# A change to a kernel

A Trainium2 kernel in raw Bass. Each change is traced through the code before it is run; then its result is given, and at the end why.

## The inputs

From the reference program:

~~~python
D_MODEL = 1024
BATCH = 1
SEQ = 256
DEPTH = 1
CHUNK = 64
N_MEM = 256
BRANCH_WIDTH = 512
N_BRANCH = 3
HEAD_DIM = 64
FOX_HEADS = BRANCH_WIDTH // HEAD_DIM
CONV_K = 3
CONV_GROUPS = 8
XA_HEADS = 4
XA_HEAD_DIM = BRANCH_WIDTH // XA_HEADS
Q_BLOCK = 128
N_EXPERTS = 32
TOP_K = 4
D_FF = D_MODEL
SWIGLU_ALPHA = 1.702
SWIGLU_LIMIT = 7.0
NORM_EPS = 1e-5
QK_EPS = 1e-6
PROJ_SPLITS = (BRANCH_WIDTH, BRANCH_WIDTH, BRANCH_WIDTH, FOX_HEADS,
               BRANCH_WIDTH, BRANCH_WIDTH, BRANCH_WIDTH, BRANCH_WIDTH, N_BRANCH * D_MODEL)
PROJ_COLS = 7 * BRANCH_WIDTH + FOX_HEADS + N_BRANCH * D_MODEL
kernel_name = 'hybrid_fox_shortconv_memxattn_moe'
_drawn_inputs = setup_inputs
def setup_inputs(seed: int = 0) -> dict:
    key = jax.random.key(seed)
    ks = jax.random.split(key, 24)
    L = DEPTH
    f32 = jnp.float32
    def nrm(k, shape, scale):
        return jax.random.normal(k, shape, f32) * scale
    return {
        'x': nrm(ks[0], (BATCH, SEQ, D_MODEL), 1.0),
        'mem': nrm(ks[1], (BATCH, N_MEM, D_MODEL), 1.0),
        'norm1_g': 1.0 + nrm(ks[2], (L, D_MODEL), 0.02),
        'w_in': nrm(ks[3], (L, D_MODEL, PROJ_COLS), D_MODEL ** -0.5),
        'b_forget': 3.0 + nrm(ks[4], (L, FOX_HEADS), 0.5),
        'b_gate': nrm(ks[5], (L, N_BRANCH, D_MODEL), 0.1),
        'fox_q_g': 1.0 + nrm(ks[6], (L, HEAD_DIM), 0.02),
        'fox_k_g': 1.0 + nrm(ks[7], (L, HEAD_DIM), 0.02),
        'conv_w': nrm(ks[8], (L, CONV_K, BRANCH_WIDTH), CONV_K ** -0.5),
        'mem_norm_g': 1.0 + nrm(ks[9], (L, D_MODEL), 0.02),
        'w_mem_kv': nrm(ks[10], (L, D_MODEL, 2 * BRANCH_WIDTH), D_MODEL ** -0.5),
        'xa_q_g': 1.0 + nrm(ks[11], (L, XA_HEAD_DIM), 0.02),
        'xa_k_g': 1.0 + nrm(ks[12], (L, XA_HEAD_DIM), 0.02),
        'w_branch': nrm(ks[13], (L, N_BRANCH, BRANCH_WIDTH, D_MODEL), BRANCH_WIDTH ** -0.5),
        'w_out': nrm(ks[14], (L, D_MODEL, D_MODEL), D_MODEL ** -0.5),
        'norm2_g': 1.0 + nrm(ks[15], (L, D_MODEL), 0.02),
        'w_router': nrm(ks[16], (L, D_MODEL, N_EXPERTS), D_MODEL ** -0.5),
        'b_router': nrm(ks[17], (L, N_EXPERTS), 0.01),
        'w_up': nrm(ks[18], (L, N_EXPERTS, D_MODEL, 2 * D_FF), D_MODEL ** -0.5),
        'b_up': nrm(ks[19], (L, N_EXPERTS, 2 * D_FF), 0.01),
        'w_down': nrm(ks[20], (L, N_EXPERTS, D_FF, D_MODEL), D_FF ** -0.5),
        'b_down': nrm(ks[21], (L, N_EXPERTS, D_MODEL), 0.01),
    }
def setup_inputs(seed=0):
    import zlib
    import numpy as np
    out = dict(_drawn_inputs(seed))
    spreads = {}
    factors = {'fox_q_g': 3.649,
     'fox_k_g': 14.236,
     'mem_norm_g': 4.431,
     'xa_q_g': 6.778,
     'xa_k_g': 5.674,
     'b_router': 9.037,
     'b_up': 24.32,
     'b_down': 28.024,
     'norm2_g': 3.4}
    for name, (base, spread) in spreads.items():
        noise = np.random.default_rng([zlib.crc32(name.encode()), seed]).standard_normal(out[name].shape)
        drawn = base * np.exp(spread * noise) if base else spread * noise
        out[name] = __import__('jax').numpy.asarray(drawn.astype(out[name].dtype))
    for name, factor in factors.items():
        out[name] = (out[name] * factor).astype(out[name].dtype)
    return out
~~~

## The kernel

This version passes the check below. Parts that the changes do not touch are left out, as marked.

~~~python
from contextlib import ExitStack
import concourse.bass as bass
from concourse import mybir
F32 = mybir.dt.float32
F32R = mybir.dt.float32r
BF16 = mybir.dt.bfloat16
I32 = mybir.dt.int32
U32 = mybir.dt.uint32
ALU = mybir.AluOpType
ACT = mybir.ActivationFunctionType
AX = mybir.AxisListType.X
P = 128
SEQ = 256
NT = SEQ // P
D = 1024
KD = D // P
W = 512
KB = W // P
FOX_H, FOX_D = 8, 64
MEM_H, MEM_D = 4, 128
NEXP, TOPK, FF = 32, 4, 1024
NORM_EPS, QK_EPS = 1e-5, 1e-6
ALPHA, LIMIT = 1.702, 7.0
SLOTS = 64
EXTRA = (SEQ * TOPK - 1) // SLOTS
EXTRA_COLS = EXTRA + 1
TABLE = NEXP + EXTRA_COLS + 4
UP_ROWS, DOWN_ROWS = 2, 4
# ... lines 29 to 35 stand in the diff
C_G2_UP = 41
NCOLS = 49
R_NEG, R_POS, R_END = 64, 96, 104
STAT = [0, 2, 4, 20, 36, 44, 52, 56]
def blocks_and_pieces():
    blocks = [("q",), ("k",), ("v",), ("mk",), ("mv",), ("xq",), ("cu",), ("cc",), ("cb",)]
    for branch in (1, 2, 0):
        for half in range(2):
# ... lines 44 to 50 left out
BLOCKS, PIECES = blocks_and_pieces()
NP = len(PIECES)
BLOCK_NO = {b: n for n, b in enumerate(BLOCKS)}
LAST_PIECE = {}
# ... lines 55 to 75 left out
JOBS = auxiliary_jobs()
# ... lines 77 to 86 left out
class Region:
    def __init__(self, nc, start, end):
        self.nc, self.at, self.end = nc, start, end
    def place(self, name, shape, dt):
        size = BYTES[dt]
        for n in shape[1:]:
            size *= n
        tile = self.nc.alloc_sbuf_tensor_at(name, shape, dt, offset=self.at)
        self.at += -(-size // 32) * 32
        assert self.at <= self.end, (name, self.at, self.end)
        return tile
def jobs_at(step):
    return [(n, kind, arg) for n, (s, kind, arg) in enumerate(JOBS) if s == step]
def hybrid_block(nc, x_d, mem_d, w_in, w_kv, w_branch, w_out, w_up, w_down,
                 cols_d, spread_d, wf_d, wr_d, b_gate, b_up, b_down, out):
    ctx = ExitStack()
    with ctx:
        def sb(name, shape, dt, where=None):
            return (where or always).place(name, shape, dt)
        def sem(name):
            return ctx.enter_context(nc.semaphore(name))
        base, top = -(-nc.sbuf_base // 32) * 32, nc.sbuf_base + nc.sbuf_bytes_remaining
        slot_bytes = UP_ROWS * 2 * FF * 4
        always = Region(nc, base, top)
        ident = sb("ident", [P, P], F32)
        x1 = sb("x1", [P, NT, D], F32)
        cols = sb("cols", [P, NCOLS], F32)
# ... lines 114 to 121 stand in the diff
        bias_down = sb("bias_down", [96, D], BF16)
        ident_rep = sb("ident_rep", [P, NEXP], BF16)
# ... lines 124 to 127 left out
        pick = sb("pick", [P, NT, SLOTS], F32)
        meta = sb("meta", [1, EXTRA_COLS + 1], I32)
        bias_sel = sb("bias_sel", [96, SLOTS], BF16)
        comb_tab = sb("comb_tab", [P, NT, TABLE], F32)
# ... lines 132 to 163 left out
        def halves_of(slot):
            first = start_ring + slot * slot_bytes
            return Region(nc, first, first + slot_bytes // 2), Region(nc, first + slot_bytes // 2, first + slot_bytes)
        raw, w_lo = [], []
        second_half = []
        for i in range(4):
            lower, upper = halves_of(6 + i)
            at = lower.at
# ... lines 172 to 177 left out
        w_hi = [sb(f"w_hi{i}", [P, KB, W], F32R, second_half[2 + i]) for i in range(2)]
# ... lines 179 to 196 left out
        end_gate = f.at
# ... lines 198 to 200 left out
        pos_tab = sb("pos_tab", [P, NT, TABLE], F32, f)
        exp_sel = sb("exp_sel", [P, TABLE], F32, f)
        slot_w = sb("slot_w", [P, 1], F32, f)
        m = Region(nc, start_m, start_gate)
        xgT = sb("xgT", [P, KD, SLOTS], F32, m)
# ... lines 206 to 212 left out
        m = Region(nc, start_gate, end_gate)
        glu = sb("glu", [P, W], F32, m)
# ... lines 215 to 222 stand in the diff
        t = Region(nc, start_y_lo, end_y_lo)
        logits = sb("logits", [P, NT, NEXP], F32, t)
        top_v = sb("top_v", [P, NT, 8], F32, t)
        others = sb("others", [P, NT, NEXP], F32, t)
        top_den = sb("top_den", [P, NT, 2], F32, t)
# ... lines 228 to 243 stand in the diff
        brow_loaded = sem("brow_loaded")
        brow_used = sem("brow_used")
# ... lines 246 to 255 left out
        half_used = sem("half_used")
# ... lines 257 to 260 left out
        aux_free = [sem(f"aux_free{b}") for b in range(4)]
# ... lines 262 to 269 left out
        prob_ready = sem("prob_ready")
        conv_y = sem("conv_y")
# ... lines 272 to 277 stand in the diff
        dve_step = sem("dve_step")
        wr_loaded = sem("wr_loaded")
        x1T_ready = sem("x1T_ready")
        wr_scaled = sem("wr_scaled")
        x1T_act = sem("x1T_act")
        x1T_dve = sem("x1T_dve")
        logit_parts = sem("logit_parts")
# ... lines 285 to 287 left out
        top_ready = sem("top_ready")
# ... lines 289 to 291 left out
        extra_ready = sem("extra_ready")
        first_ready = sem("first_ready")
        table_ready = sem("table_ready")
        list_ready = sem("list_ready")
        list_read = sem("list_read")
        xtab_ready = sem("xtab_ready")
        meta_ready = sem("meta_ready")
        slot_loaded = [sem(f"slot_loaded{s}") for s in range(RING)]
        slot_used = [sem(f"slot_used{s}") for s in range(RING)]
        pick_ready = sem("pick_ready")
# ... lines 302 to 307 stand in the diff
        xg_turned = sem("xg_turned")
        xg_ready = sem("xg_ready")
# ... lines 310 to 328 left out
        def block_done(eng, b):
            eng.wait_ge(half_used, 2 * LAST_PIECE[b] + 2)
# ... lines 331 to 347 left out
        def piece_source(p):
            block, half = PIECES[p]
            kind = block[0]
            rows = slice(half * KB * P, (half + 1) * KB * P)
# ... lines 352 to 448 left out
            def chained(ins):
                steps[0] += 1
                ins.then_inc(pool_step, 1)
                pool.wait_ge(pool_step, steps[0])
# ... lines 453 to 552 left out
        def _(act):
# ... lines 554 to 685 left out
            for step in range(0, NP):
                if step == 0:
# ... lines 688 to 693 left out
                    nc.scalar.activation(wf_hi[:], wf[:], ACT.Copy).then_inc(wf_hi_done, 1)
# ... lines 695 to 711 left out
                if step in bias_steps:
# ... lines 713 to 719 stand in the diff
                    act.wait_ge(x1T_ready, 1)
# ... lines 721 to 734 stand in the diff
            def item(n):
                nc.scalar.activation(ms[:, 0:1], minus_half[:, 0:1], ACT.Sigmoid)
                act.wait_ge(glu_ready, n)
                nc.scalar.activation(sig[:], glu[:], ACT.Sigmoid, scale=ALPHA).then_inc(sig_ready, 1)
                copy_gathered(n + 1)
                act.wait_ge(aT_done, n)
                nc.scalar.activation(aT[:].rearrange("p k s -> p (k s)"), bank_t[:], ACT.Copy).then_inc(aT_ready, 1)
                act.wait_ge(pickT_ready, n)
                act.wait_ge(y_done, n)
                nc.scalar.activation(y_hi[:], bank_cy[:], ACT.Copy, scale=slot_w[:, 0:1]).then_inc(y_hi_ready, 1)
            with act.Fori(1, NEXP + 1) as n:
                item(n)
            act.wait_ge(meta_ready, 1)
# ... lines 748 to 752 left out
        def _(dve):
            steps = [0]
            def chained(ins):
                steps[0] += 1
                ins.then_inc(dve_step, 1)
                dve.wait_ge(dve_step, steps[0])
            def plain_f32(ap):
                return ap.bitcast(F32)
            def split_lo(p, halves=(0, 1)):
                for h in halves:
                    s = 2 * p + h
                    dve.wait_ge(hi_done, s + 1)
                    nc.vector.tensor_tensor(w_lo[p % 4][:, 2 * h:2 * h + 2], raw[p % 4][:, 2 * h:2 * h + 2],
                                            plain_f32(w_hi[p % 2][:, 2 * h:2 * h + 2]), ALU.subtract).then_inc(lo_done, 1)
# ... lines 767 to 867 left out
            def finish_block(b):
# ... lines 869 to 895 left out
                elif kind == "cb":
# ... lines 897 to 904 left out
                    nc.vector.tensor_tensor(yT_lo[1][:], conv_out[:], plain_f32(yT_hi[1][:]),
                                            ALU.subtract).then_inc(block_free[n % 2], 1)
                elif kind == "proj":
                    g = (n - BLOCK_NO[("proj", 1, 0)]) // 2
                    half = slice(b[2] * W, (b[2] + 1) * W)
# ... lines 910 to 923 left out
                elif kind == "out":
                    half = slice(b[1] * W, (b[1] + 1) * W)
# ... lines 926 to 934 stand in the diff
                nc.vector.tensor_scalar(xs[:, t], x1[:, t], rstd[:, STAT[0] + t:STAT[0] + t + 1], None, ALU.mult).then_inc(xs_ready, 1)
# ... lines 936 to 940 left out
            nc.vector.tensor_tensor(wf_lo[:], wf[:], plain_f32(wf_hi[:]), ALU.subtract).then_inc(wf_lo_done, 1)
            for step in range(0, NP):
# ... lines 943 to 946 left out
                done = [b for b in BLOCKS if LAST_PIECE[b] == step - 1]
# ... lines 948 to 962 left out
                if step == 0:
                    dve.wait_ge(rstd_ready, 2)
                    dve.wait_ge(aux_ready, JOB["hT", 3] + 1)
                    for t in range(NT):
                        nc.vector.tensor_scalar(xs[:, t], mem_sb[:, t], rstd[:, STAT[1] + t:STAT[1] + t + 1], None,
                                                ALU.mult).then_inc(xs_ready, 1)
# ... lines 969 to 976 stand in the diff
            dve.wait_ge(logits_ready, 1)
            for t in range(NT):
                ins = nc.vector.scalar_tensor_tensor(logits[:, t], bank_glu[:, t * NEXP:(t + 1) * NEXP],
                                                     rstd[:, STAT[6] + t:STAT[6] + t + 1], spread[:], ALU.mult, ALU.add)
            chained(ins)
# ... lines 982 to 988 stand in the diff
                                              imm_value=-HUGE)
            chained(ins)
            nc.vector.tensor_scalar(chosen3[:, :, 0], others[:], -HUGE, None, ALU.is_equal).then_inc(chosen_ready, 1)
            dve.wait_ge(chosen_ready, 1)
# ... lines 993 to 998 stand in the diff
            dve.wait_ge(chosen_ready, 3)
# ... lines 1000 to 1008 stand in the diff
                                                  ALU.is_equal, ALU.mult)
                ins.then_inc(pick_ready, 1)
# ... lines 1011 to 1015 left out
            def build_bias_sel(col):
                nc.vector.tensor_scalar(bias_sel[:], ones_bf[0:96, 0:SLOTS], exp_sel[0:96, col], None,
                                        ALU.mult).then_inc(bias_sel_ready, 1)
            def move_gathered(n):
                dve.wait_ge(xg_turned, n - 1)
                order = "p (h q) -> p q h"
                gain = cols[:, C_G2_UP:C_G2_UP + KD].rearrange(order, h=2).unsqueeze(3)
                nc.vector.tensor_tensor(xgT[:].rearrange("p (h q) s -> p q h s", h=2),
                                        bank_glu[:].rearrange("p (q h s) -> p q h s", q=KD // 2, h=2),
                                        gain.to_broadcast([P, KD // 2, 2, SLOTS]), ALU.mult).then_inc(xg_ready, 1)
            def move_pair(pair):
                dve.wait_ge(pair_gathered, pair + 1)
                k = slice(2 * pair, 2 * pair + 2)
                gain = cols[:, C_G2_UP + 2 * pair:C_G2_UP + 2 * pair + 2].unsqueeze(2)
                nc.vector.tensor_tensor(xgT[:, k], pair_bank[pair][:, 0:2 * SLOTS].rearrange("p (k s) -> p k s", k=2),
                                        gain.to_broadcast([P, 2, SLOTS]), ALU.mult).then_inc(pair_ready, 1)
            build_bias_sel(slice(0, 1))
            dve.wait_ge(slots_ready, 2)
# ... lines 1034 to 1046 stand in the diff
            chained(nc.vector.tensor_reduce(top_den[:, :, 0], soft[:], AX, ALU.add))
# ... lines 1048 to 1079 stand in the diff
                dve.wait_ge(glu_ready, n)
                dve.wait_ge(sig_ready, n)
                nc.vector.tensor_tensor(sig[:], glu[:], sig[:], ALU.mult).then_inc(gated_ready, 1)
                dve.wait_ge(up_done, n)
                nc.vector.tensor_scalar(bank_lin[:], bank_lin[:], LIMIT, -LIMIT, ALU.min, ALU.max
                                        ).then_inc(lin_ready, 1)
                dve.wait_ge(gated_ready, n)
                dve.wait_ge(lin_ready, n)
                nc.vector.scalar_tensor_tensor(sig[:], bank_lin[:], 1.0, sig[:], ALU.add, ALU.mult
                                               ).then_inc(a_ready, 1)
                dve.wait_ge(gathered, n)
                build_pick_w(bass.ds(n - 1, 1))
                build_pick(bass.ds(n + 1, 1))
                dve.wait_ge(pick_wT_done, n)
                nc.vector.tensor_scalar(pickT[:].rearrange("p t s -> p (t s)"), bank_lin[:, 0:NT * P], 0.0, None,
                                        ALU.is_gt)
                nc.vector.tensor_reduce(slot_w[:], bank_lin[:, 0:NT * P], AX, ALU.add).then_inc(pickT_ready, 1)
                move_gathered(n + 1)
                dve.wait_ge(y_done, n)
                build_bias_sel(bass.ds(n, 1))
                dve.wait_ge(pickT_ready, n)
# ... lines 1101 to 1107 stand in the diff
                with dve.Fori(NEXP + 1, NEXP + 1 + more) as n:
                    item(n)
            for t in range(NT):
                for h in range(2):
                    dve.wait_ge(scattered, 4 * more + (4 * (NEXP - 1) + 2 * t + h + 1))
                    s = slice(h * W, (h + 1) * W)
                    nc.vector.tensor_tensor(x1[:, t, s], acc[2 * t + h][:], x1[:, t, s], ALU.add).then_inc(out_ready, 1)
        @block.tensor
        def _(pe):
            def bank_of(j):
                if j >= 4:
                    pe.wait_ge(aux_free[j % 4], j // 4)
                return aux[j % 4]
            def job_read(kind, arg):
                j = JOB[kind, arg]
                pe.wait_ge(aux_free[j % 4], j // 4 + 1)
# ... lines 1124 to 1231 left out
            def piece(p):
                b, half = PIECES[p]
                kind = b[0]
                n = BLOCK_NO[b]
                banks = acc[2 * (n % 2):2 * (n % 2) + 2]
# ... lines 1237 to 1266 left out
                for h in range(2):
                    s = 2 * p + h
                    pe.wait_ge(lo_done, s + 1)
# ... lines 1270 to 1284 stand in the diff
                        lo_k = z_lo[:, k - 4] if kind == "out" and half == 1 else a_lo[:, k]
                        opening = half == 0 and h == 0 and i == 0
                        closing = last and h == 1 and i == 1
                        wh, wl = w_hi[p % 2][:, 2 * h + i], w_lo[p % 4][:, 2 * h + i]
# ... lines 1289 to 1296 left out
                        else:
                            for t in range(NT):
                                ts = slice(t * P, (t + 1) * P)
# ... lines 1300 to 1303 left out
                    ins.then_inc(half_used, 1)
                    if p == NP - 1:
                        transpose_x1_first()
            def transpose_x1_first():
                pe.wait_ge(x1_ready, 2)
                for g in range(2):
                    pe.wait_ge(aux_free[g], len([j for j in range(len(JOBS)) if j % 4 == g]))
                    for i in range(2):
                        for t in range(NT):
                            k = 2 * g + i
# ... lines 1314 to 1325 stand in the diff
                nc.tensor.matmul(acc[0][:, 0:P], ident[:], ident[:], start=True, stop=True)
            for t in range(NT):
# ... lines 1328 to 1338 left out
            def logit_products(t, h):
                for i in range(KD // 2):
                    moving = x1T_a[:, i, t * P:(t + 1) * P] if h == 0 else x1T_b[:, t, i]
                    ins = nc.tensor.matmul(acc[2 + t][32 * i:32 * i + 32, 0:P], wr[:, h * (KD // 2) + i], moving,
                                           start=(h == 0), stop=(h == 1), skip_group_check=True)
                return ins
# ... lines 1345 to 1372 stand in the diff
            nc.tensor.matmul(acc[3][:, NEXP:2 * NEXP], ones_bf[:], hot[0], start=True, stop=False)
            nc.tensor.matmul(acc[3][:, NEXP:2 * NEXP], tri_upto[:], hot[1], start=False, stop=True
                             ).then_inc(slots_ready, 1)
            pe.wait_ge(chosen_ready, 2)
            for t in range(NT):
                ins = nc.tensor.matmul(bank_glu[0:96, 0:2],
                                       chosen3[:, t].rearrange("p a e -> p (a e)"), ones_bf[:, 0:2],
# ... lines 1380 to 1386 stand in the diff
                                               x1[:, t, half * W:(half + 1) * W],
                                               start=(t == 0), stop=(t == NT - 1), skip_group_check=True)
                ins.then_inc(gathered, 1)
            def turn_gathered(n):
                pe.wait_ge(xg_tok_ready, n - 1)
                for q in range(KD // 2):
                    c, j = q // UP_ROWS, q % UP_ROWS
                    n = UP_ROWS * P
                    rows = xg_tok[:, c * n:(c + 1) * n].rearrange("s (p j) -> s j p", j=UP_ROWS)[:, j]
                    ins = nc.tensor.transpose(bank_glu[:, q * P:(q + 1) * P], rows, ident[:])
# ... lines 1397 to 1411 stand in the diff
            def list_first():
                pe.wait_ge(extra_ready, 2)
                nc.tensor.matmul(bank_t[0:96, 0:2], block_tri[:], extra_bf[:], start=True, stop=True
                                 ).then_inc(first_ready, 1)
            def list_transposes():
                pe.wait_ge(list_read, 1)
# ... lines 1418 to 1422 left out
                ins.then_inc(list_ready, 1)
            def list_products():
                pe.wait_ge(xtab_ready, 1)
# ... lines 1426 to 1433 left out
                nc.tensor.matmul(bank_t[0:1, 128 + EXTRA_COLS:128 + EXTRA_COLS + 1], ones_f[:, 0:1],
                                 extra[0:32, 0:1], start=True, stop=True).then_inc(list_ready, 1)
            def scatter(n, opening=False):
# ... lines 1437 to 1439 left out
                for t in range(NT):
                    for part in (y_hi, y_lo):
                        for half in range(2):
                            s = slice(64 * half, 64 * half + 64)
                            ins = nc.tensor.matmul(acc[2 * t + half][:], pickT[s, t], part[s, :],
# ... lines 1445 to 1451 stand in the diff
                        ins = nc.tensor.matmul(bank[64 * half:64 * half + 64, :], xgT[:, k],
# ... lines 1453 to 1458 left out
                for k in range(KD - UP_ROWS):
                    c, j = k // UP_ROWS, k % UP_ROWS
                    if j == 0:
                        pe.wait_ge(slot_loaded[slot_of[c]], loads[c])
# ... lines 1463 to 1477 stand in the diff
                            for half in range(2):
# ... lines 1479 to 1494 stand in the diff
                    ins.then_inc(done, 1)
                if not first_item:
# ... lines 1497 to 1503 stand in the diff
                                              sig[:].rearrange("s (p j) -> s j p", j=DOWN_ROWS)[:, j], ident[:])
# ... lines 1505 to 1511 left out
                for half in range(2):
                    nc.tensor.matmul(bank_cy[64 * half:64 * half + 64, :], bias_sel[:],
                                     bias_down[:, half * W:(half + 1) * W], start=True, stop=False,
                                     skip_group_check=True)
                pe.wait_ge(aT_ready, n)
                for m in range(KD):
# ... lines 1518 to 1521 left out
                    if j == 0:
                        pe.wait_ge(slot_loaded[slot], loads[c])
# ... lines 1524 to 1533 left out
                        turn_gathered(n + 1)
# ... lines 1535 to 1541 stand in the diff
                    slots = [(NEXP * CHUNKS + c) % RING for c in range(CHUNKS)]
                    item(n, slots, [16 * n + 16 * (loads_of(s, NEXP * CHUNKS) - NEXP) for s in slots])
            scatter(more + NEXP)
def kernel(**inputs):
# ... lines 1546 to 1549 left out
    cols = np.zeros((P, NCOLS), np.float32)
# ... lines 1551 to 1574 left out
~~~

## The check

Each version is built for the chip and then run in the instruction-level simulator with its race detector on. The run must end, and the outputs must be finite and agree with the reference within bounds. A version can fail by a data race, a semaphore race, a deadlock, NaN or inf, wrong values, a read of memory that it has not written, or a refusal by the build. The simulator fills memory that was never written with NaN and refuses most reads of bytes that still belong to an earlier tile.

## Change 1, to the kernel above

~~~diff
--- before.py
+++ after.py
@@ -29,7 +29,8 @@
 UP_CHUNKS, DOWN_CHUNKS = KD // UP_ROWS, KD // DOWN_ROWS
 CHUNKS = UP_CHUNKS + DOWN_CHUNKS
 RING = 12
-WARM_UP, KEEP_UP = 14, (1, 3, 1, 6, 3)
+WARM_UP, KEEP_UP = 14, (1, 7, 1)
+LIST_ITEM = 12
 NEG, HUGE = -1.0e30, 3.0e38
 C_G1, C_GM, C_G2, C_CONV = 0, 8, 16, 24
 C_XQ, C_XK, C_FQ, C_FK, C_BF = 36, 37, 38, 39, 40
@@ -114,8 +115,11 @@
         qcols = sb("qcols", [P, 2], F32)
         spread = sb("spread", [P, NEXP], F32)
         iota = sb("iota", [P, SLOTS], F32)
+        start_ss = always.at
         ss = sb("ss", [P, STAT[7]], F32)
+        end_ss = always.at
         ms = sb("ms", [P, 16], F32)
+        start_rstd = always.at
         rstd = sb("rstd", [P, STAT[7]], F32)
         minus_half = sb("minus_half", [P, 16], F32)
         bias_up = sb("bias_up", [96, 2 * FF], BF16)
@@ -215,8 +219,8 @@
         sig = sb("sig", [P, W], F32, m)
         xg_tok = sb("xg_tok", [P, W], F32, Region(nc, start_y_hi, start_y_lo))
         pick_w = sb("pick_w", [P, NT, 2, SLOTS], F32, Region(nc, start_y_lo, end_y_lo))
-        ones_f = sb("ones_f", [32, P], F32, Region(nc, start_y_hi, start_y_lo))
-        part = sb("part", [P, NT, P], F32, Region(nc, start_y_hi + P * 4, start_y_lo))
+        ones_f = sb("ones_f", [32, P], F32, Region(nc, start_gate, end_gate))
+        part = sb("part", [P, NT, P], F32, Region(nc, start_y_hi, start_y_lo))
         x1T_a = sb("x1T_a", [P, KD // 2, SEQ], F32, Region(nc, start_m, start_y_hi))
         x1T_b = sb("x1T_b", [P, NT, KD // 2, P], F32, Region(nc, start_gate, end_gate))
         posT = sb("posT", [32, 2, NT, P], F32, Region(nc, start_aT, start_y_hi))
@@ -228,16 +232,18 @@
         ntop = sb("ntop", [P, NT], F32, t)
         soft = sb("soft", [P, NT, NEXP], F32, t)
         chosen3 = sb("chosen3", [P, NT, 3, NEXP], BF16, t)
+        hot_rstd = sb("hot_rstd", [P, NT], F32, t)
+        t = Region(nc, start_ss, end_ss)
+        first = sb("first", [96, 2], F32, t)
+        xt = sb("xt", [96, 3, EXTRA_COLS], F32, t)
+        t = Region(nc, start_rstd, start_rstd + STAT[6] * 4)
         count = sb("count", [96, 4], F32, t)
         extra = sb("extra", [96, 2], F32, t)
         extra_bf = sb("extra_bf", [96, 2], BF16, t)
-        first = sb("first", [96, 2], F32, t)
-        xt = sb("xt", [96, 3, EXTRA_COLS], F32, t)
-        hot_rstd = sb("hot_rstd", [P, NT], F32, t)
         acc = [ctx.enter_context(nc.psum_tensor(f"acc{b}", [P, W], F32)) for b in range(4)]
         aux = [ctx.enter_context(nc.psum_tensor(f"aux{b}", [P, W], F32)) for b in range(4)]
         bank_glu, bank_lin, bank_cy, bank_t = aux
-        pair_bank = [bank_cy, bank_t, acc[1], acc[2]]
+        pair_bank = [bank_cy, bank_t]
         x_loaded = [sem(f"x_loaded{t}") for t in range(NT)]
         mem_loaded = [sem(f"mem_loaded{t}") for t in range(NT)]
         params_loaded = sem("params_loaded")
@@ -272,6 +278,7 @@
         conv_hi = sem("conv_hi")
         merged_done = sem("merged_done")
         last_tile0 = sem("last_tile0")
+        last_cols0 = sem("last_cols0")
         x1_ready = sem("x1_ready")
         x1_squared = sem("x1_squared")
         act_step = sem("act_step")
@@ -302,6 +309,9 @@
         gathered = sem("gathered")
         pair_gathered = sem("pair_gathered")
         pair_ready = sem("pair_ready")
+        tok_gathered = sem("tok_gathered")
+        tok_copied = sem("tok_copied")
+        tok_turned = sem("tok_turned")
         row_used = sem("row_used")
         row_loaded = sem("row_loaded")
         xg_tok_ready = sem("xg_tok_ready")
@@ -713,7 +723,7 @@
                     bias_rows(bias_steps.index(step))
             for h in range(2):
                 for t in range(NT):
-                    act.wait_ge(x1_ready, 2 * h + t + 1)
+                    act.wait_ge(x1_ready, {(0, 0): 1, (0, 1): 2, (1, 0): 3, (1, 1): 5}[h, t])
                     nc.scalar.activation(acc[2 * (1 - h) + t][:], x1[:, t, h * W:(h + 1) * W], ACT.Square,
                                          accum_out=ss[:, STAT[6] + 2 * t + h:STAT[6] + 2 * t + h + 1]).then_inc(x1_squared, 1)
                 if h == 0:
@@ -721,14 +731,16 @@
                     nc.scalar.activation(x1T_a[:, 0:2], aux[0][:].rearrange("p (k s) -> p k s", k=2), ACT.Copy
                                          ).then_inc(x1T_act, 1)
                 else:
-                    act.wait_ge(x1T_ready, 3)
-                    nc.scalar.activation(x1T_b[:, 0], aux[2][:].rearrange("p (k s) -> p k s", k=KD // 2), ACT.Copy
+                    act.wait_ge(x1T_ready, 5)
+                    nc.scalar.activation(x1T_b[:, 1, 2:4], aux[0][:, 0:SEQ].rearrange("p (k s) -> p k s", k=2), ACT.Copy
                                          ).then_inc(x1T_act, 1)
             act.wait_ge(logit_parts, 1)
             nc.scalar.activation(part[:, 0], acc[2][:, 0:P], ACT.Copy).then_inc(part_act, 1)
             act.wait_ge(top_ready, 1)
             for t in range(NT):
                 nc.scalar.activation(soft[:, t], logits[:, t], ACT.Exp, bias=ntop[:, t:t + 1]).then_inc(soft_ready, 1)
+            act.wait_ge(tok_gathered, 1)
+            nc.scalar.activation(xg_tok[:, 0:2 * P], acc[2][:, 0:2 * P], ACT.Copy).then_inc(tok_copied, 1)
             def copy_gathered(n):
                 act.wait_ge(gathered, n - 1)
                 nc.scalar.activation(xg_tok[:], bank_cy[:], ACT.Copy).then_inc(xg_tok_ready, 1)
@@ -926,9 +938,16 @@
                     for t in range(NT):
                         if b[1] == 1 and t == 0:
                             dve.wait_ge(last_tile0, 1)
+                        elif b[1] == 1:
+                            dve.wait_ge(last_cols0, 1)
+                            nc.vector.tensor_tensor(x1[:, t, W:W + SEQ], banks[t][:, 0:SEQ], x1[:, t, W:W + SEQ],
+                                                    ALU.add).then_inc(x1_ready, 1)
+                            half = slice(W + SEQ, D)
+                            block_done(dve, b)
                         else:
                             block_done(dve, b)
-                        nc.vector.tensor_tensor(x1[:, t, half], banks[t][:], x1[:, t, half],
+                        cols_of_bank = slice(half.start - b[1] * W, W)
+                        nc.vector.tensor_tensor(x1[:, t, half], banks[t][:, cols_of_bank], x1[:, t, half],
                                                 ALU.add).then_inc(x1_ready, 1)
             for t in range(NT):
                 dve.wait_ge(rstd_ready if t else rstd_tile0, 1)
@@ -969,8 +988,11 @@
             dve.wait_ge(x1T_ready, 2)
             nc.vector.tensor_copy(x1T_a[:, 2:4], aux[1][:].rearrange("p (k s) -> p k s", k=2)).then_inc(x1T_dve, 1)
             finish_block(("out", 1))
+            dve.wait_ge(x1T_ready, 3)
+            nc.vector.tensor_copy(x1T_b[:, 0], aux[2][:].rearrange("p (k s) -> p k s", k=KD // 2)).then_inc(x1T_dve, 1)
             dve.wait_ge(x1T_ready, 4)
-            nc.vector.tensor_copy(x1T_b[:, 1], aux[3][:].rearrange("p (k s) -> p k s", k=KD // 2)).then_inc(x1T_dve, 1)
+            nc.vector.tensor_copy(x1T_b[:, 1, 0:2], aux[3][:, 0:SEQ].rearrange("p (k s) -> p k s", k=2)
+                                  ).then_inc(x1T_dve, 1)
             dve.wait_ge(logit_parts, 2)
             nc.vector.tensor_copy(part[:, 1], acc[3][:, 0:P]).then_inc(part_dve, 1)
             dve.wait_ge(rstd_ready, 7)
@@ -982,7 +1004,6 @@
             for t in range(NT):
                 ins = nc.vector.max(top_v[:, t], logits[:, t])
             chained(ins)
-            nc.vector.tensor_scalar(ntop[:], top_v[:, :, 0], -1.0, None, ALU.mult).then_inc(top_ready, 1)
             chained(nc.vector.memset(top_v[:, :, TOPK:8], HUGE))
             for t in range(NT):
                 ins = nc.vector.match_replace(out=others[:, t], in_to_replace=top_v[:, t], in_values=logits[:, t],
@@ -993,6 +1014,7 @@
             chosen = chosen3[:, :, 0]
             nc.vector.tensor_copy(chosen3[:, :, 1:3], chosen.unsqueeze(2).to_broadcast([P, NT, 2, NEXP])
                                   ).then_inc(chosen_ready, 1)
+            nc.vector.tensor_scalar(ntop[:], top_v[:, :, 0], -1.0, None, ALU.mult).then_inc(top_ready, 1)
             nc.vector.tensor_tensor(hot_rstd[:], chosen[:, :, 0], rstd[:, STAT[6]:STAT[6] + NT], ALU.mult
                                     ).then_inc(chosen_ready, 1)
             dve.wait_ge(const_built, built("tables"))
@@ -1000,9 +1022,8 @@
             dve.wait_ge(slots_ready, 1)
             slots = acc[3][:, 0:NT * NEXP].rearrange("p (t e) -> p t e", t=NT)
             for t in range(NT):
-                ins = nc.vector.tensor_scalar(pick[:, t], iota[:], slots[:, t, 0:1], hot_rstd[:, t:t + 1],
-                                              ALU.is_equal, ALU.mult)
-            ins.then_inc(pick_ready, 1)
+                nc.vector.tensor_scalar(pick[:, t], iota[:], slots[:, t, 0:1], hot_rstd[:, t:t + 1],
+                                        ALU.is_equal, ALU.mult).then_inc(pick_ready, 1)
             def build_pick(col):
                 for t in range(NT):
                     ins = nc.vector.tensor_scalar(pick[:, t], iota[:], pos_tab[:, t, col], rstd[:, STAT[6] + t:STAT[6] + t + 1],
@@ -1034,13 +1055,6 @@
             nc.vector.tensor_copy(count[:, 0:1], bank_glu[0:96, 0:1]).then_inc(extra_ready, 1)
             nc.vector.tensor_tensor(pos_tab[:, :, 0:NEXP], slots, chosen, ALU.mult).then_inc(table_ready, 1)
             move_pair(0)
-            dve.wait_ge(extra_ready, 1)
-            chained(nc.vector.tensor_scalar(count[:, 1:2], count[:, 0:1], float(SLOTS), None, ALU.is_gt))
-            chained(nc.vector.scalar_tensor_tensor(count[:, 2:3], count[:, 0:1], 2.0 * SLOTS, count[:, 1:2],
-                                                   ALU.is_gt, ALU.add))
-            chained(nc.vector.scalar_tensor_tensor(extra[:, 0:1], count[:, 0:1], 3.0 * SLOTS, count[:, 2:3],
-                                                   ALU.is_gt, ALU.add))
-            nc.vector.tensor_copy(extra_bf[:], extra[:, 0:1].to_broadcast([96, 2])).then_inc(extra_ready, 1)
             move_pair(1)
             dve.wait_ge(soft_ready, 2)
             chained(nc.vector.tensor_tensor(soft[:], soft[:], chosen, ALU.mult))
@@ -1048,32 +1062,43 @@
             chained(nc.vector.reciprocal(top_den[:, :, 1], top_den[:, :, 0]))
             nc.vector.tensor_tensor(comb_tab[:, :, 0:NEXP], soft[:],
                                     top_den[:, :, 1:2].to_broadcast([P, NT, NEXP]), ALU.mult).then_inc(table_ready, 1)
-            chained(nc.vector.memset(ones_f[:], 1.0))
-            move_pair(2)
-            move_pair(3)
+            dve.wait_ge(tok_turned, 1)
+            gain = cols[:, C_G2_UP + 4:C_G2_UP + 8].rearrange("p (h j) -> p j h", h=2).unsqueeze(3)
+            nc.vector.tensor_tensor(xgT[:, 4:8].rearrange("p (h j) s -> p j h s", h=2),
+                                    acc[1][:, 0:2 * P].rearrange("p (j h s) -> p j h s", j=2, h=2),
+                                    gain.to_broadcast([P, 2, 2, SLOTS]), ALU.mult).then_inc(pair_ready, 1)
             dve.wait_ge(table_ready, 1)
-            dve.wait_ge(pair_gathered, 4)
             build_pick(slice(1, 2))
-            dve.wait_ge(first_ready, 1)
-            nc.vector.tensor_copy(first[:, 0:1], bank_t[0:96, 0:1]).then_inc(list_read, 1)
-            dve.wait_ge(list_read, 1)
-            chained(nc.vector.tensor_scalar(xt[:, 0], iota[0:96, 0:EXTRA_COLS], first[:, 0:1], -1.0, ALU.subtract, ALU.add))
-            chained(nc.vector.tensor_scalar(xt[:, 1], xt[:, 0], 0.0, None, ALU.is_ge))
-            chained(nc.vector.scalar_tensor_tensor(exp_sel[0:96, NEXP:NEXP + EXTRA_COLS], xt[:, 0], extra[:, 0:1],
-                                                   xt[:, 1], ALU.is_lt, ALU.mult))
-            chained(nc.vector.scalar_tensor_tensor(xt[:, 2], xt[:, 0], 1.0, exp_sel[0:96, NEXP:NEXP + EXTRA_COLS],
-                                                   ALU.add, ALU.mult))
-            chained(nc.vector.tensor_scalar(xt[:, 2], xt[:, 2], -float(SLOTS), None, ALU.mult))
-            dve.wait_ge(list_ready, 1)
-            nc.vector.tensor_copy(posT[:], bank_t[0:32, :].rearrange("p (a t s) -> p a t s", a=2, t=NT)
-                                  ).then_inc(xtab_ready, 1)
-            dve.wait_ge(list_ready, 2)
-            nc.vector.tensor_copy(pos_tab[:, :, NEXP:NEXP + EXTRA_COLS],
-                                  bank_t[:, 0:NT * EXTRA_COLS].rearrange("p (t j) -> p t j", t=NT))
-            nc.vector.tensor_copy(comb_tab[:, :, NEXP:NEXP + EXTRA_COLS],
-                                  bank_t[:, SEQ:SEQ + NT * EXTRA_COLS].rearrange("p (t j) -> p t j", t=NT))
-            nc.vector.tensor_copy(meta[0:1, :], bank_t[0:1, 128:128 + EXTRA_COLS + 1]).then_inc(meta_ready, 1)
-            dve.wait_ge(meta_ready, 1)
+            def list_extras():
+                dve.wait_ge(extra_ready, 1)
+                chained(nc.vector.tensor_scalar(count[:, 1:2], count[:, 0:1], float(SLOTS), None, ALU.is_gt))
+                chained(nc.vector.scalar_tensor_tensor(count[:, 2:3], count[:, 0:1], 2.0 * SLOTS, count[:, 1:2],
+                                                       ALU.is_gt, ALU.add))
+                chained(nc.vector.scalar_tensor_tensor(extra[:, 0:1], count[:, 0:1], 3.0 * SLOTS, count[:, 2:3],
+                                                       ALU.is_gt, ALU.add))
+                nc.vector.tensor_copy(extra_bf[:], extra[:, 0:1].to_broadcast([96, 2])).then_inc(extra_ready, 1)
+                chained(nc.vector.memset(ones_f[:], 1.0))
+                dve.wait_ge(first_ready, 1)
+                nc.vector.tensor_copy(first[:, 0:1], bank_t[0:96, 0:1]).then_inc(list_read, 1)
+                dve.wait_ge(list_read, 1)
+                chained(nc.vector.tensor_scalar(xt[:, 0], iota[0:96, 0:EXTRA_COLS], first[:, 0:1], -1.0,
+                                                ALU.subtract, ALU.add))
+                chained(nc.vector.tensor_scalar(xt[:, 1], xt[:, 0], 0.0, None, ALU.is_ge))
+                chained(nc.vector.scalar_tensor_tensor(exp_sel[0:96, NEXP:NEXP + EXTRA_COLS], xt[:, 0], extra[:, 0:1],
+                                                       xt[:, 1], ALU.is_lt, ALU.mult))
+                chained(nc.vector.scalar_tensor_tensor(xt[:, 2], xt[:, 0], 1.0, exp_sel[0:96, NEXP:NEXP + EXTRA_COLS],
+                                                       ALU.add, ALU.mult))
+                chained(nc.vector.tensor_scalar(xt[:, 2], xt[:, 2], -float(SLOTS), None, ALU.mult))
+                dve.wait_ge(list_ready, 1)
+                nc.vector.tensor_copy(posT[:], bank_t[0:32, :].rearrange("p (a t s) -> p a t s", a=2, t=NT)
+                                      ).then_inc(xtab_ready, 1)
+                dve.wait_ge(list_ready, 2)
+                nc.vector.tensor_copy(pos_tab[:, :, NEXP:NEXP + EXTRA_COLS],
+                                      bank_t[:, 0:NT * EXTRA_COLS].rearrange("p (t j) -> p t j", t=NT))
+                nc.vector.tensor_copy(comb_tab[:, :, NEXP:NEXP + EXTRA_COLS],
+                                      bank_t[:, SEQ:SEQ + NT * EXTRA_COLS].rearrange("p (t j) -> p t j", t=NT))
+                nc.vector.tensor_copy(meta[0:1, :], bank_t[0:1, 128:128 + EXTRA_COLS + 1]).then_inc(meta_ready, 1)
+                dve.wait_ge(meta_ready, 1)
             def item(n):
                 dve.wait_ge(glu_done, n)
                 nc.vector.tensor_scalar(glu[:], bank_glu[:], LIMIT, None, ALU.min).then_inc(glu_ready, 1)
@@ -1101,7 +1126,10 @@
                 dve.wait_ge(y_hi_ready, n)
                 nc.vector.scalar_tensor_tensor(y_lo[:], bank_cy[:], slot_w[:, 0:1], plain_f32(y_hi[:]),
                                                ALU.mult, ALU.subtract).then_inc(y_lo_ready, 1)
-            with dve.Fori(1, NEXP + 1) as n:
+            with dve.Fori(1, LIST_ITEM) as n:
+                item(n)
+            list_extras()
+            with dve.Fori(LIST_ITEM, NEXP + 1) as n:
                 item(n)
             more = dve.value_load(meta[0:1, EXTRA_COLS:EXTRA_COLS + 1], min_val=0, max_val=EXTRA)
             with dve.If(more > 0):
@@ -1270,15 +1298,17 @@
                     if p < 2:
                         job_read("hT", s)
                     if p == NP - 1 and h == 1:
-                        for t in range(NT):
+                        for t, c, done in ((0, slice(0, W), last_tile0), (1, slice(0, SEQ), last_cols0),
+                                           (1, slice(SEQ, W), half_used)):
                             ts = slice(t * P, (t + 1) * P)
                             for i in range(2):
                                 k = half * KB + 2 * h + i
-                                wh, wl = w_hi[p % 2][:, 2 * h + i], w_lo[p % 4][:, 2 * h + i]
+                                wh, wl = w_hi[p % 2][:, 2 * h + i, c], w_lo[p % 4][:, 2 * h + i, c]
                                 for m, (a_, w_) in enumerate(((hT_hi[:, k], wh), (hT_hi[:, k], wl), (z_lo[:, k - 4], wh))):
-                                    ins = nc.tensor.matmul(banks[t][:], a_[:, ts], w_, start=False,
-                                                           stop=i == 1 and m == 2)
-                            ins.then_inc(half_used if t else last_tile0, 1)
+                                    ins = nc.tensor.matmul(banks[t][:, c], a_[:, ts], w_, start=False,
+                                                           stop=i == 1 and m == 2,
+                                                           skip_group_check=c.start == SEQ)
+                            ins.then_inc(done, 1)
                         continue
                     for i in range(2):
                         k = half * KB + 2 * h + i
@@ -1314,12 +1344,10 @@
                             ins = nc.tensor.transpose(aux[g][:, i * SEQ + t * P:i * SEQ + (t + 1) * P],
                                                       x1[:, t, k * P:(k + 1) * P], ident[:])
                     ins.then_inc(x1T_ready, 1)
-            def transpose_x1_second(t):
-                pe.wait_ge(x1_ready, 3 + t)
-                pe.wait_ge(aux_free[2 + t], len([j for j in range(len(JOBS)) if j % 4 == 2 + t]))
-                for i in range(KD // 2):
-                    k = KD // 2 + i
-                    ins = nc.tensor.transpose(aux[2 + t][:, i * P:(i + 1) * P], x1[:, t, k * P:(k + 1) * P], ident[:])
+            def transpose_x1_second(t, blocks, bank, ready):
+                pe.wait_ge(x1_ready, ready)
+                for i, k in enumerate(blocks):
+                    ins = nc.tensor.transpose(bank[:, i * P:(i + 1) * P], x1[:, t, k * P:(k + 1) * P], ident[:])
                 ins.then_inc(x1T_ready, 1)
             pe.wait_ge(const_built, built("ident"))
             for _ in range(WARM_UP):
@@ -1345,28 +1373,30 @@
             def keep_up(times):
                 for _ in range(times):
                     nc.tensor.matmul(bank_lin[:], ones_bf[0:96], bias_up[:, 0:W], start=True, stop=True)
-            pe.wait_ge(x1_squared, 2)
             pe.wait_ge(x1T_act, 1)
             pe.wait_ge(x1T_dve, 1)
+            for bank in (2, 3):
+                pe.wait_ge(aux_free[bank], len([j for j in range(len(JOBS)) if j % 4 == bank]))
+            transpose_x1_second(0, (4, 5, 6, 7), aux[2], 3)
+            transpose_x1_second(1, (4, 5), aux[3], 4)
+            transpose_x1_second(1, (6, 7), aux[0], 5)
+            pe.wait_ge(x1_squared, 2)
             pe.wait_ge(wr_scaled, 1)
             for t in range(NT):
                 logit_products(t, 0)
-            transpose_x1_second(0)
             pe.wait_ge(const_built, built("tables"))
+            pe.wait_ge(x1T_dve, 2)
+            logit_products(0, 1).then_inc(logit_parts, 1)
+            pe.wait_ge(x1T_dve, 3)
+            pe.wait_ge(x1T_act, 2)
+            logit_products(1, 1).then_inc(logit_parts, 1)
             keep_up(KEEP_UP[0])
-            transpose_x1_second(1)
-            keep_up(KEEP_UP[1])
-            pe.wait_ge(x1T_act, 2)
-            logit_products(0, 1).then_inc(logit_parts, 1)
-            pe.wait_ge(x1T_dve, 2)
-            logit_products(1, 1).then_inc(logit_parts, 1)
-            keep_up(KEEP_UP[2])
             for t, ready in enumerate((part_act, part_dve)):
                 pe.wait_ge(ready, 1)
                 ins = nc.tensor.matmul(bank_glu[:, t * NEXP:(t + 1) * NEXP], part[:, t], exp_sel[:, 0:NEXP],
                                        start=True, stop=True, skip_group_check=True)
             ins.then_inc(logits_ready, 1)
-            keep_up(KEEP_UP[3])
+            keep_up(KEEP_UP[1])
             pe.wait_ge(chosen_ready, 1)
             hot = [chosen3[:, t, 0] for t in range(NT)]
             nc.tensor.matmul(acc[3][:, 0:NEXP], tri_upto[:], hot[0], start=True, stop=True)
@@ -1380,7 +1410,7 @@
                                        start=(t == 0), stop=(t == 1))
             ins.then_inc(slots_ready, 1)
             def gather(n):
-                pe.wait_ge(pick_ready, n)
+                pe.wait_ge(pick_ready, n + 1)
                 for t in range(NT):
                     for half in range(2):
                         ins = nc.tensor.matmul(bank_cy[64 * half:64 * half + 64, :], pick[:, t],
@@ -1397,15 +1427,30 @@
                 ins.then_inc(xg_turned, 1)
             def gather_pair(pair):
                 bank = pair_bank[pair]
-                for i in range(2):
-                    for t in range(NT):
+                for t in range(NT):
+                    if pair == 0:
+                        pe.wait_ge(pick_ready, t + 1)
+                    for i in range(2):
                         c = pair * UP_ROWS * P
                         rows = x1[:, t, c:c + UP_ROWS * P].rearrange("s (p j) -> s j p", j=UP_ROWS)[:, i]
                         ins = nc.tensor.matmul(bank[:, i * SLOTS:(i + 1) * SLOTS], rows, pick[:, t],
+                                               start=(t == 0 and i == 0), stop=(t == NT - 1), skip_group_check=True)
+                ins.then_inc(pair_gathered, 1)
+            def gather_rest():
+                for t in range(NT):
+                    for half in range(2):
+                        c = (2 + half) * UP_ROWS * P
+                        ins = nc.tensor.matmul(acc[2][64 * half:64 * half + 64, 0:2 * P], pick[:, t],
+                                               x1[:, t, c:c + UP_ROWS * P],
                                                start=(t == 0), stop=(t == NT - 1), skip_group_check=True)
-                ins.then_inc(pair_gathered, 1)
-            keep_up(KEEP_UP[4])
-            pe.wait_ge(pick_ready, 1)
+                ins.then_inc(tok_gathered, 1)
+            def turn_rest():
+                pe.wait_ge(tok_copied, 1)
+                for j in range(UP_ROWS):
+                    rows = xg_tok[:, 0:UP_ROWS * P].rearrange("s (p j) -> s j p", j=UP_ROWS)[:, j]
+                    ins = nc.tensor.transpose(acc[1][:, j * P:(j + 1) * P], rows, ident[:])
+                ins.then_inc(tok_turned, 1)
+            keep_up(KEEP_UP[2])
             for pair in range(2):
                 gather_pair(pair)
             pe.wait_ge(extra_ready, 1)
@@ -1445,7 +1490,8 @@
                                                    start=opening and part is y_hi, stop=True, skip_group_check=True)
                             if part is y_lo:
                                 ins.then_inc(scattered, 1)
-            def item(n, slot_of, loads, first_item=False, second_item=False, rows_apart=False):
+            def item(n, slot_of, loads, first_item=False, second_item=False, rows_apart=False,
+                     list_item=False):
                 def up_product(k, bank, c0):
                     w_rows = ring[:, slot_of[k // UP_ROWS]].rearrange("p (j n) -> p j n", j=UP_ROWS)[:, k % UP_ROWS]
                     for half in range(2):
@@ -1463,15 +1509,17 @@
                         if rows_apart and c == 0:
                             pe.wait_ge(row_loaded, 16)
                         if first_item:
-                            pe.wait_ge(pair_ready, c + 1)
+                            pe.wait_ge(pair_ready, min(c, 2) + 1)
                     up_product(k, bank_glu, 0)
                     ins = up_product(k, bank_lin, FF)
                     if first_item and k == 0:
                         ins.then_inc(row_used, 1)
                     if j == UP_ROWS - 1:
                         ins.then_inc(slot_used[slot_of[c]], 1)
-                    if first_item and k in (0, 1):
-                        gather_pair(2 + k)
+                    if first_item and k == 0:
+                        gather_rest()
+                    if first_item and k == 1:
+                        turn_rest()
                     if k == (2 if first_item else 0):
                         pe.wait_ge(bias_sel_ready, n)
                         for bank, c0 in ((bank_glu, 0), (bank_lin, FF)):
@@ -1479,16 +1527,14 @@
                                 nc.tensor.matmul(bank[64 * half:64 * half + 64, :], bias_sel[:],
                                                  bias_up[:, c0 + half * W:c0 + (half + 1) * W],
                                                  start=False, stop=False, skip_group_check=True)
-                    if first_item and k == 2:
+                    if list_item and k == 1:
                         list_first()
-                    if first_item and k == 3:
+                    if list_item and k == 3:
                         list_transposes()
-                    if first_item and k == 5:
+                    if list_item and k == 5:
                         list_products()
                 c = UP_CHUNKS - 1
                 pe.wait_ge(slot_loaded[slot_of[c]], loads[c])
-                if first_item:
-                    pe.wait_ge(pair_ready, c + 1)
                 for bank, c0, done in ((bank_glu, 0, glu_done), (bank_lin, FF, up_done)):
                     for k in range(KD - UP_ROWS, KD):
                         ins = up_product(k, bank, c0)
@@ -1497,7 +1543,7 @@
                     scatter(n - 1, second_item)
                 gather(n + 1)
                 pe.wait_ge(a_ready, n)
-                if first_item:
+                if list_item:
                     pe.wait_ge(meta_ready, 1)
                 for j in range(DOWN_ROWS):
                     ins = nc.tensor.transpose(bank_t[:, j * P:(j + 1) * P],
@@ -1535,7 +1581,7 @@
             for n in range(1, NEXP + 1):
                 chunks = range(CHUNKS * (n - 1), CHUNKS * n)
                 item(n, [g % RING for g in chunks], [16 * (g // RING + 1) for g in chunks], n == 1, n == 2,
-                     n == RING // CHUNKS + 1)
+                     n == RING // CHUNKS + 1, n == LIST_ITEM)
             more = pe.value_load(meta[0:1, EXTRA_COLS:EXTRA_COLS + 1], min_val=0, max_val=EXTRA)
             with pe.If(more > 0):
                 with pe.Fori(NEXP + 1, NEXP + 1 + more) as n:
~~~

### Trace

1. The diff, hunk by hunk.
   - `KEEP_UP` has 3 entries; `LIST_ITEM = 12`.
   - `first` and `xt` go over `ss`; `count`, `extra`, `extra_bf` over the first `STAT[6] * 4` bytes of `rstd`; `hot_rstd` stays in `t`.
   - `ones_f` goes over the gate region (`glu`), `part` to `start_y_hi`; `pair_bank` shrinks to two.
   - New semaphores `last_cols0`, `tok_gathered`, `tok_copied`, `tok_turned`.
   - ACT: waits on `x1_ready` 1, 2, 3, 5; copies `aux[0]` to `x1T_b[:, 1, 2:4]`; copies `acc[2]` to `xg_tok`.
   - DVE: the last out tile is added in two column halves; `x1T_b` copies change; `ntop` moves; `pick_ready` rises per t; the extras move into `list_extras` before item 12; one move fills `xgT[:, 4:8]`.
   - PE: the last half piece runs in three groups over `acc[0]` and both halves of `acc[1]`; the second transposes, `gather(n)`, `gather_pair`, `gather_rest`, `turn_rest` and the `list_item` points change.

2. Space. `EXTRA` = 1023 // 64 = 15, so `EXTRA_COLS` = 16. `ss` is 56 × 4 = 224 bytes. `first` takes 32 and `xt` 3 × 16 × 4 = 192, total 224: it fits exactly. `count`, `extra`, `extra_bf` take 32 each, 96 of 208 bytes. `rstd` columns 52 and 53, which `build_pick` reads in every item, start at byte 208 and survive. `part` takes 1024 bytes and `ones_f` 512, inside regions that hold 2048-byte tiles.

3. Does the last out block count right? `x1_ready` reaches 2 with out 0, 3 with tile 0 of out 1, 4 with `x1[:, 1, 512:768]`, 5 with 768:1024. `cols_of_bank` is 0:512 for b[1]==0, 0:512 for tile 0, 256:512 for the last part. ACT's square of (1, 1) waits 5. `half_used` still gets one increment from this half piece, through the third group, so `block_done` is met.

4. What orders PE and DVE on `acc[1]`? The groups are `(0, slice(0, W), last_tile0), (1, slice(0, SEQ), last_cols0), (1, slice(SEQ, W), half_used)`. Taking out 1's banks as `acc[0:2]`, consistent with ACT's squares using `acc[2 * (1 - h) + t]`, the second group ends with `last_cols0` and the third follows at once: six matmuls writing `banks[1][:, 256:512]`. No `pe.wait_ge` stands between them.
   DVE runs `dve.wait_ge(last_cols0, 1)` and then `tensor_tensor(x1[:, t, W:W + SEQ], banks[t][:, 0:SEQ], ...)`. Its wait for the third group, `block_done(dve, b)`, comes only after that read. The bytes are disjoint: 0:1024 against 1024:2048. The bank is the same 2 KiB, on all four quadrants.
   The Trainium skill's PSUM page says that two engines on one bank and quadrant at once raise `PSUM_COLLISION`, disjoint columns included, and that the reader gets wrong data. DVE is still busy with tile 0's 512-column add when the wait is met, perhaps. That add starts after `last_tile0`, while PE runs group two (six matmuls of 256 columns) and then group three. Could the tile 0 add always outlast group three? Nothing but timing says so, and no semaphore does. The old code split only between `acc[0]` and `acc[1]`, so it had no such pair. This stays open as a conflict.

5. The written bits there. All three groups have `start=False`, so no bits are cleared and both halves add onto the earlier sum. `skip_group_check` is set for the third group, which writes after the second's stop. Values are right if no collision occurs.

6. Second transposes. `x1T_ready` is 2 after the first function, then 3 (`aux[2]`), 4 (`aux[3]`), 5 (`aux[0]`). `aux[0]` is free because PE waited for `x1T_act` 1. DVE waits 3 and 4, ACT 5. The three copies fill `x1T_b[:, 0]`, `[:, 1, 0:2]` and `[:, 1, 2:4]`. PE waits for `x1T_dve` 2, then 3 with `x1T_act` 2. Each read has its writer, and here the banks are separate.

7. `logit_products(t, 0)` opens `acc[2 + t]` after `x1_squared` 2, so ACT's squares into those banks are over. `keep_up` writes `aux[1]`, read by DVE before `x1T_dve` 1. Indices 0, 1, 2 fit `KEEP_UP`.

8. `pick_ready`: two increments for slot 1, a third from `build_pick(slice(1, 2))`; `gather(2)` waits 3. `gather(13)` waits 14 = 3 + 11 builds in items 1 to 11. It closes.

9. `gather_pair`: only (t 0, i 0) starts, clearing the bank's bits; i 1 at t 0 overwrites where bits are clear; t 1 adds. Correct under the skill's rule on `first_mm`.

10. The rest of the first gather. `gather_rest` starts each half in its own quadrants of `acc[2]`, already copied by ACT into `part` (`part_act`). ACT copies both 64-row halves to `xg_tok`; PE transposes them into `acc[1]` columns j·128 + h·64 + s; DVE maps (h j) to k = 4 + 2h + j with matching gains. `xg_tok` overwrites `part` only after PE's logit products, through `tok_gathered`. PE waits `pair_ready` 1, 2, 3 at c = 0, 1, 2; the third needs `tok_turned`, issued at k = 1. There is no cycle. `build_pick(slice(1, 2))` overwrites `pick` only after `tok_turned`, behind the gather in PE order.

11. The lists in item 12. DVE runs items 1 to 11, then `list_extras`; PE reaches `list_first` at k 1 of item 12, needing `xg_ready` and `bias_sel` made in item 11. `extra_ready` 2, `first_ready`, `list_read`, `list_ready` 1, `xtab_ready`, `list_ready` 2, `meta_ready` alternate without a cycle. `bank_t` was last read by ACT before `aT_ready` 11, which PE waited for. `posT` lies on `aT`, whose item 11 reads precede `list_ready` 1 and whose item 12 write follows `meta_ready`.

12. Is `ones_f` on `glu` safe? The memset follows DVE's waits on `sig_ready` 11 and `gated_ready` 11, so no reader of the old `glu` remains. PE reads `ones_f` at k 5 of item 12, before `glu_done` 12, which DVE needs before writing `glu`. `count` in `rstd` survives items 1 to 11. The extra columns of `pos_tab` are first used in item 31. All close.

13. `ntop` reads column 0 of `top_v`, which the memset of columns 4 to 7 leaves alone; ACT waits `top_ready`. Closed.

14. Weighing. Counts, overlays and handshakes close. The one open place is step 4: DVE reads half of a PSUM bank while PE writes the other half, ordered by nothing. Whether it shows depends on overlap in time and on the checker treating a bank as one unit; byte ranges alone do not clash. The forecast is a PSUM bank conflict, with a pass as the alternative.

Verdict before the run: it fails with a data race (chance of passing: 46 in 100).

### Result

The version failed with a data race.

~~~text
PsumBankConflict: PSUM bank conflict (core 0): DVE READ(acc1) and the earlier PE WRITE(acc1) both use PSUM bank 1, partitions 0-31, and nothing orders them: the earlier instruction is PE instruction #1356 and engine DVE is only synchronized with PE instructions through #1350.
Prior Instruction I-3859 :  PE Matmult out=[dt.float32@acc1_set+256:[[512, 128], [1, 256]]] in=[dt.float32r@w_hi1_106_set+1792:[[2048, 128], [1, 256]], dt.float32r@z_lo_121_set+896:[[1024, 128], [1, 128]]] start_tensor_calc=False stop_tensor_calc=True tile_size=(128, 128) tile_position=(0, 0)  update:S[half_used]++1
Current Instruction I-1948 : DVE TensorTensor wait:S[last_cols0]>=1 out=[dt.float32@x1_50_set+1536:[[2048, 128], [1, 256]]] in=[dt.float32@acc1_set:[[512, 128], [1, 256]], dt.float32@x1_50_set+1536:[[2048, 128], [1, 256]]] op=AluOpType.add  update:S[x1_ready]++1
~~~

## Trying a fix

Step 4 found it: the DVE add behind `last_cols0` reads `acc1` columns 0:256 while PE's third group, which raises `half_used`, writes columns 256:512 (`acc1_set+256`). DVE is synchronized through PE #1350 only, and that matmul is #1356. `block_done` must precede the first read of the bank.

~~~diff
--- before.py
+++ after.py
@@ -941,8 +941,8 @@
                         elif b[1] == 1:
                             dve.wait_ge(last_cols0, 1)
+                            block_done(dve, b)
                             nc.vector.tensor_tensor(x1[:, t, W:W + SEQ], banks[t][:, 0:SEQ], x1[:, t, W:W + SEQ],
                                                     ALU.add).then_inc(x1_ready, 1)
                             half = slice(W + SEQ, D)
-                            block_done(dve, b)
                         else:
                             block_done(dve, b)
~~~

With `block_done` moved ahead of both column adds, the third group has finished before DVE touches `acc1`. The adds stay split, so `x1_ready` still reaches 4 and 5 separately and the blocks 4 and 5 can be transposed before the last add. PE waits for nothing new in these groups, so no cycle arises, and no count or space changes. The remaining risk is a second fault in the overlays or the list moved to item 12, which the early stop hid. Chance of passing: 80 in 100.

The patched version passed the check.

The run confirms that the added order cures the fault and that the rest of the change passes with it; the patched version was not run on a chip. The add of columns 0:256 no longer overlaps the third group, and the wait for `last_cols0` is now redundant. "`block_done` must precede the first read" is too strong: PE could instead wait for `x1_ready` 4 before the third group. The hunks were not tested one by one.

## Why change 1 failed

The rule that decides the case, in the message and on the Trainium skill's PSUM page, is that two engines must be ordered per bank and quadrant, not per address. Before the change DVE read tile 1's bank only after `block_done(dve, b)`, and the early read behind `last_tile0` was of another bank.

A run on a chip could go wrong whenever the accesses overlap: the page measured a collision between a TensorE write and a reader at disjoint columns, with mostly wrong data read. This kernel was not run on one.

The trace in hindsight. The forecast was right, and step 4 decided it. The result settles its doubt about timing: the checker asks for an order, and none existed. Step 14 left open whether a bank counts as one unit; it does, per bank and partition group. Step 4 took out 1's banks as `acc[0:2]` by inference from ACT's squares, since `BLOCKS` is partly left out; the message's `acc1` confirms tile 1's bank.

To carry over. When a matmul group on one PSUM bank is split by columns so that another engine can start on the finished part, check that the other engine's access is ordered against the later matmuls into the same bank and quadrants, because disjoint columns do not separate them.
